# A change to a kernel

A Trainium2 kernel in raw Bass. Each change is traced through the code before it is run; then its result is given, and at the end why.

## The inputs

From the reference program:

~~~python
D_MODEL = 1024
BATCH = 1
SEQ = 256
DEPTH = 1
DEC_BATCH = 1
DEC_SEQ = 512
PAST_LEN = 128
N_META = 16
EPS = 1e-6
D_FF = 2816
SSD_D_INNER = D_MODEL
SSD_HEADDIM = 64
SSD_HEADS = SSD_D_INNER // SSD_HEADDIM
SSD_GROUPS = 4
SSD_STATE = 128
SSD_CONV = 5
SSD_CHUNK = 128
SSD_GN = SSD_GROUPS * SSD_STATE
SSD_CONV_DIM = SSD_D_INNER + 2 * SSD_GN
HG_WIDTH = D_MODEL
HG_HEADDIM = 128
HG_HEADS = HG_WIDTH // HG_HEADDIM
HG_CHUNK = 64
IN_WIDTHS = (SSD_D_INNER, SSD_CONV_DIM, 2 * SSD_HEADS, HG_WIDTH, 2 * HG_WIDTH, HG_WIDTH, HG_WIDTH, 2 * D_MODEL)
IN_COLS = sum(IN_WIDTHS)
kernel_name = 'hybrid_ssd_hgrn2_bidir_encoder'
_drawn_inputs = setup_inputs
def setup_inputs(seed: int = 0) -> dict:
    key = jax.random.key(seed)
    ks = jax.random.split(key, 26)
    nrm = lambda k, shape, scale: jax.random.normal(k, shape, jnp.float32) * scale
    gain = lambda k, shape: 1.0 + 0.05 * jax.random.normal(k, shape, jnp.float32)
    dt0 = jnp.exp(jax.random.uniform(ks[0], (DEPTH, 2, SSD_HEADS), jnp.float32, np.log(1e-3), np.log(1e-1)))
    return {
        'x_prompt': nrm(ks[1], (BATCH, SEQ, D_MODEL), 1.0),
        'x_sample': nrm(ks[2], (DEC_BATCH, DEC_SEQ, D_MODEL), 1.0),
        'meta_tokens': nrm(ks[3], (N_META, D_MODEL), 1.0),
        'ffn1_norm': gain(ks[4], (DEPTH, D_MODEL)),
        'ffn1_w_gate_up': nrm(ks[5], (DEPTH, D_MODEL, 2 * D_FF), D_MODEL ** -0.5),
        'ffn1_w_down': nrm(ks[6], (DEPTH, D_FF, D_MODEL), D_FF ** -0.5),
        'mix_norm': gain(ks[7], (DEPTH, D_MODEL)),
        'w_in': nrm(ks[8], (DEPTH, D_MODEL, IN_COLS), D_MODEL ** -0.5),
        'ssd_conv_w': nrm(ks[9], (DEPTH, SSD_CONV, SSD_CONV_DIM), SSD_CONV ** -0.5),
        'ssd_conv_b': nrm(ks[10], (DEPTH, SSD_CONV_DIM), 0.02),
        'ssd_dt_bias': dt0 + jnp.log(-jnp.expm1(-dt0)),
        'ssd_a_log': jnp.log(jax.random.uniform(ks[11], (DEPTH, 2, SSD_HEADS), jnp.float32, 1.0, 16.0)),
        'ssd_d': gain(ks[12], (DEPTH, SSD_HEADS)),
        'ssd_norm': gain(ks[13], (DEPTH, SSD_D_INNER)),
        'ssd_w_proj': nrm(ks[14], (DEPTH, SSD_D_INNER, D_MODEL), SSD_D_INNER ** -0.5),
        'hg_lb_table': nrm(ks[15], (2, DEPTH + 1, HG_WIDTH), 0.1),
        'hg_norm': gain(ks[16], (DEPTH, HG_WIDTH)),
        'hg_w_proj': nrm(ks[17], (DEPTH, HG_WIDTH, D_MODEL), HG_WIDTH ** -0.5),
        'w_out': nrm(ks[18], (DEPTH, D_MODEL, D_MODEL), D_MODEL ** -0.5),
        'ffn2_norm': gain(ks[19], (DEPTH, D_MODEL)),
        'ffn2_w_gate_up': nrm(ks[20], (DEPTH, D_MODEL, 2 * D_FF), D_MODEL ** -0.5),
        'ffn2_w_down': nrm(ks[21], (DEPTH, D_FF, D_MODEL), D_FF ** -0.5),
        'final_norm': gain(ks[22], (D_MODEL,)),
    }
def setup_inputs(seed=0):
    import zlib
    import numpy as np
    out = dict(_drawn_inputs(seed))
    spreads = {}
    factors = {'ssd_conv_b': 3.891,
     'ssd_d': 5.606,
     'hg_lb_table': 8.0,
     'hg_norm': 4.17,
     'ffn2_norm': 3.323}
    for name, (base, spread) in spreads.items():
        noise = np.random.default_rng([zlib.crc32(name.encode()), seed]).standard_normal(out[name].shape)
        drawn = base * np.exp(spread * noise) if base else spread * noise
        out[name] = __import__('jax').numpy.asarray(drawn.astype(out[name].dtype))
    for name, factor in factors.items():
        out[name] = (out[name] * factor).astype(out[name].dtype)
    return out
~~~

## The kernel

This version passes the check below. Parts that the changes do not touch are left out, as marked.

~~~python
from contextlib import ExitStack
import concourse.bass as bass
from concourse import mybir
P = 128
F32 = mybir.dt.float32
F32R = mybir.dt.float32r
I32 = mybir.dt.int32
ALU = mybir.AluOpType
ACT = mybir.ActivationFunctionType
D = 1024
KT = D // P
D_FF = 2816
N_META, N_P, N_S = 16, 256, 512
NT = N_META + N_P + N_S
NX = N_P + N_S
HEADS, GROUPS, HPG, STATE, PD = 16, 4, 4, 128, 64
# ... lines 17 to 20 left out
PC = 2 * BANK - NT
SPLIT = NT - BANK
Z0, X0, B0, C0, DT0 = 0, D, 2 * D, 2 * D + 512, 3 * D
HQ0 = DT0 + 2 * HEADS
HF0, HI0, HG0, GA0 = HQ0 + D, HQ0 + 3 * D, HQ0 + 4 * D, HQ0 + 5 * D
FF_GROUPS = [(0, 8), (8, 7), (15, 7)]
# ... lines 27 to 30 left out
NC = NX // P
CP = N_P // P
CO_CHUNK = [N_META + P * c + (0 if c < CP else 2 + N_META) for c in range(NC)]
META = NC
FFN_JOBS = sum(2 * n + KT for _, n in FF_GROUPS)
# ... lines 36 to 47 left out
class Tally:
    def __init__(self, eng, sem):
        self.eng, self.sem, self.n, self.stride, self.i, self.start = eng, sem, 0, 0, None, 0
    def add(self, ins):
        ins.then_inc(self.sem, 1)
        self.n += 1
    def wait(self, back=0):
        self.eng.wait_ge(self.sem, lin(self.n - back, self.stride, self.i))
# ... lines 56 to 61 left out
def build(nc, x_prompt, x_sample, meta_tokens, ffn1_norm, ffn1_w_gate_up, ffn1_w_down, mix_norm, w_in,
# ... lines 63 to 65 left out
    with ctx:
        def sb(name, shape, dt=F32, where=ctx):
            return where.enter_context(nc.sbuf_tensor(name, shape, dt))
        def sem(name):
            return ctx.enter_context(nc.semaphore(name))
# ... lines 71 to 77 left out
        ident = sb("ident", [P, P])
# ... lines 79 to 95 left out
        ec_t = sb("ec_t", [P, NC, 2, HEADS])
        drow = sb("drow", [P, HEADS])
        acc = sb("acc", [P, NT])
        sq = [sb(f"sq{s}", [P, NT]) for s in range(2)]
        rs = sb("rs", [P, NT])
        tmp = [sb(f"tmp{s}", [P, NT]) for s in range(2)]
        cw = vec_a[:, 0:(TAPS + 1) * 16].rearrange("p (k t) -> p k t", t=16)
        lbt = vec_a[:, 96:128].rearrange("p (d l t) -> p d l t", d=2, l=2)
        norm_w = {n: vec_b[:, KT * k:KT * (k + 1)] for k, n in enumerate(["ffn1", "mix", "ssd", "hg", "ffn2", "final"])}
        def scope(make):
            with ExitStack() as s:
                return make(lambda name, shape, dt=F32: sb(name, shape, dt, s))
        def ffn_mem(new, t):
# ... lines 109 to 115 stand in the diff
        m_s = scope(lambda new: dict(
            ya=new("ya", [P, KT, NX]), _pad=new("pad_s", [P, KT * N_META]),
            ci=[new(f"ci{s}", [P, CI]) for s in range(2)], ca=new("ca", [P, CO]),
            co=[new(f"co{s}", [P, CO]) for s in range(4)], gw=new("gw", [P, TAPS + 1, 4]), gn=new("gn", [P, 2]),
            gd=new("gd", [P, HPG]), gdt=new("gdt", [P, NC, 2, HPG]), gw_t=new("gw_t", [P, NC + 1, 2, HPG]),
            gcd=new("gcd", [P, NC, 2, HPG]), gec=new("gec", [P, NC, 2, HPG]),
            gah=new("gah", [P, NC, 2, HPG]), gal=new("gal", [P, NC, 2, HPG]),
            xbt=new("xbt", [P, NC + 2, 3 * P]), xw=new("xw", [P, 4, 2 * P]),
            xdt=[[new(f"xdt{s}{d}", [P, 2 * P]) for d in range(2)] for s in range(2)],
            prev=[new(f"prev{d}", [P, NC, 2 * P]) for d in range(2)],
            rh=[new(f"rh{u}", [P, HPG, P], F32R) for u in range(3)],
            rl=[new(f"rl{u}", [P, HPG, P], F32R) for u in range(3)],
            e=[new(f"e{u}", [P, HPG, P]) for u in range(4)]))
        m_a = scope(lambda new: dict(lo=new("ya_lo", [P, KT, NX], F32R), _pad=new("pad_a", [P, KT * N_META]),
                                     hi=new("ya_hi", [P, KT, NX], F32R)))
        m_h = scope(lambda new: dict(
            yb=new("yb", [P, KT, NX]), _pad=new("pad_h", [P, KT * N_META]),
            s=[[new(f"s{a}{d}", [P, NT]) for d in range(2)] for a in range(2)],
            v=[new(f"v{a}", [P, NT]) for a in range(2)], k=new("k", [P, NT]), b=new("b", [P, NT]),
            q=[[new(f"q{c}{d}", [P, NT]) for c in range(4)] for d in range(2)],
            reset=new("reset", [P, NT + 1]), dec=[new(f"dec{d}", [P, 2 * NC]) for d in range(2)],
            lo=new("hlo", [P, 2, 2]), nw=new("hnw", [P, 1]), turn=new("turn", [P, NC]),
            vt=new("vt", [P, NC + 1, P]), kt=[new(f"kt{d}", [P, NC + 1, P]) for d in range(2)],
            prev=[new(f"hprev{d}", [P, 2 * NC, P]) for d in range(2)],
            am=[[new(f"am{s}{d}", [P, P]) for d in range(2)] for s in range(2)]))
# ... lines 141 to 146 stand in the diff
        yoff = m_s["prev"][0]
        zs, ys = [v[:, 0:NX] for v in sq], [v[:, 0:NX] for v in tmp]
        gate, prod = zs, ys
        back = [v[:, 0:NX] for v in (rs, acc)]
        hg, hq = zs, ys
# ... lines 152 to 157 stand in the diff
        vec_in = sem("vec_in")
        const_ok = sem("const_ok")
        vec_mm = sem("vec_mm")
        lb_sub, lb_exp, dec_ok = sem("lb_sub"), sem("lb_exp"), sem("dec_ok")
        vec_ok = sem("vec_ok")
        x_in = [sem(f"x_in{s}") for s in range(2)]
        x_mm = sem("x_mm")
        x_ok = sem("x_ok")
        raw_in = [sem(f"raw_in{s}") for s in range(2)]
        w_hi, w_lo = sem("w_hi"), sem("w_lo")
        dense_done = sem("dense_done")
        slot_free = [sem(f"slot_free{s}") for s in range(2)]
        a_hi_ok, a_ok = sem("a_hi_ok"), sem("a_ok")
        sq_ok, acc_ok = sem("sq_ok"), sem("acc_ok")
        norm_mm, rs_ln, rs_ok = sem("norm_mm"), sem("rs_ln"), sem("rs_ok")
        tmp_ok, xh_ok = sem("tmp_ok"), sem("xh_ok")
        xn_ok = [sem("xn_even"), sem("xn_odd")]
        spill_out, spill_in = sem("spill_out"), sem("spill_in")
        dve_step, act_step, pool_step = sem("dve_step"), sem("act_step"), sem("pool_step")
        dt_exp, dt_ok, dt_mm, dt_tok, dt_sum, dt_dec, dt_all = (
            sem(n) for n in ("dt_exp", "dt_ok", "dt_mm", "dt_tok", "dt_sum", "dt_dec", "dt_all"))
        z_ok, conv_ok, co_ok, tr_mm, tr_ok = (sem(n) for n in ("z_ok", "conv_ok", "co_ok", "tr_mm", "tr_ok"))
        gat_ok, xw_ok, up_mm, up_ok = sem("gat_ok"), sem("xw_ok"), sem("up_mm"), sem("up_ok")
        off_mm, off_ok, yoff_ok = sem("off_mm"), sem("off_ok"), sem("yoff_ok")
        rh_ok, rl_ok, seg_mm, exp_ok = sem("rh_ok"), sem("rl_ok"), sem("seg_mm"), sem("exp_ok")
        cb_mm, cbm_ok, wy_ok = sem("cb_mm"), sem("cbm_ok"), sem("wy_ok")
        xdt_ok, y_mm, yz_ok, ya_ok = sem("xdt_ok"), sem("y_mm"), sem("yz_ok"), sem("ya_ok")
        pa_hi, pa_lo = sem("pa_hi"), sem("pa_lo")
        pm_out, m_in = [sem("pm_out0"), sem("pm_out1")], [sem("m_in0"), sem("m_in1")]
        f_ok, ln_ok, bc_ok, d_ok, e_ok, k_ok, q_ok = (sem(n) for n in ("f_ok", "ln_ok", "bc_ok", "d_ok", "e_ok", "k_ok", "q_ok"))
        ht_mm, ht_ok, kv_mm, kv_ok, a_mm, am_ok, o_mm = (
# ... lines 189 to 195 stand in the diff
        S_UNITS = [(c, d) for c in range(NC) for d in range(2)]
        S_STEPS = [((0, 1, 2), ()), ((3, 4, 5), (0,)), ((6, 7, 8), (1, 2)), ((9, 10, 11), (3,)), ((), (4, 5))]
        Y_STEP = [1, 2, 2, 3, 4, 4]
        def wait(eng, sem_, n, v, G):
            if G[1] is not None or v + n * G[0] > 0:
                eng.wait_ge(sem_, lin(v + n * G[0], n, G[1]))
        H_BANKS = [[(0, -1)], [(1, 3), (1, 11)], [(0, 0), (0, 4), (1, 2), (1, 10)], [(0, 1), (0, 5), (1, 1), (1, 9)],
                   [(0, 2), (0, 6), (1, 8)], [(0, 7), (1, 7)], [(0, 8), (1, 6)], [(0, 9), (1, 5)], [(0, 10)]]
        H_UPD = [v for b in H_BANKS for v in b]
        H_END = [sum(map(len, H_BANKS[:u + 1])) for u in range(len(H_BANKS))]
        X_TILES = [(meta_tokens, 0, N_META, 0)] + [(x_prompt[0], P * c, P, N_META + P * c) for c in range(CP)] + \
            [(x_sample[0], P * c, P, N_META + N_P + P * c) for c in range(NC - CP)]
        FFNS = [(0, f1, 0, ffn1_w_gate_up[0], ffn1_w_down[0]), (J_FF2, f2, N_META, ffn2_w_gate_up[0], ffn2_w_down[0])]
        def ffn_groups(j0):
            out = []
            for n, (f, k) in enumerate(FF_GROUPS):
# ... lines 212 to 216 left out
        def _(sp):
            def load(src, k, s, n=0, i=None):
                if s >= 2:
                    sp.wait_ge(w_lo, lin(s - 1, n, i))
                sp.dma_start(raw[s % 2][:, 0:k, :], src.rearrange("(k p) m -> p k m", p=P)).then_inc(raw_in[s % 2], 16)
# ... lines 222 to 224 left out
            for k in range(TAPS):
                sp.dma_start(f1["va"][16 * k:16 * (k + 1), :], ssd_conv_w[0, k].rearrange("(t p) -> t p", p=P)).then_inc(vec_in, 16)
            sp.dma_start(f1["va"][80:96, :], rows(ssd_conv_b)).then_inc(vec_in, 16)
            sp.dma_start(f1["va"][96:128, :], hg_lb_table.rearrange("d l (t p) -> (d l t) p", p=P)).then_inc(vec_in, 16)
            for k, v in enumerate((ffn1_norm, mix_norm, ssd_norm, hg_norm, ffn2_norm)):
                sp.dma_start(f1["vb"][KT * k:KT * (k + 1), :], rows(v)).then_inc(vec_in, 16)
            sp.dma_start(f1["vb"][5 * KT:6 * KT, :], final_norm.rearrange("(t p) -> t p", p=P)).then_inc(vec_in, 16)
            sp.dma_start(dtb[:, :], ssd_dt_bias.rearrange("a d h -> (d h) a")).then_inc(vec_in, 16)
            sp.dma_start(alog[:, :], ssd_a_log.rearrange("a d h -> (d h) a")).then_inc(vec_in, 16)
            sp.dma_start(drow[:, :], ssd_d.broadcast_to([P, HEADS])).then_inc(vec_in, 16)
            for n, (src, r, k, _) in enumerate(X_TILES):
                if n >= 2:
                    sp.wait_ge(x_mm, n - 1)
                sp.dma_start(f1["io"][n % 2][0:k, :], src[r:r + k, :]).then_inc(x_in[n % 2], 16)
                if n < 2:
                    load(FFNS[0][3][:, D_FF * n:D_FF * n + P], KT, n)
            def ffn(j0, _m, _c0, w_gu, w_down):
                for n, f, k, jg, jd in ffn_groups(j0):
                    first = 1 if jg == 0 else 0
                    with sp.Fori(first, k) as i:
                        load(w_gu[:, at(i, P, f * P)], KT, jg if jg >= 2 else 2, 2, i if jg >= 2 else i - 1)
                        load(w_gu[:, at(i, P, f * P + D_FF)], KT, jg + 1 if jg >= 2 else 3, 2, i if jg >= 2 else i - 1)
                    with sp.Fori(0, KT // 2) as i:
# ... lines 248 to 252 left out
            with sp.Fori(0, GROUPS) as g:
                for c, (off, step) in enumerate(((X0, 2 * P), (X0 + P, 2 * P), (B0, P), (C0, P), (Z0, 2 * P), (Z0 + P, 2 * P))):
                    load(W[:, at(g, step, off)], KT, J_SSD + c, 6, g)
            with sp.Fori(0, KT // 2) as i:
# ... lines 257 to 259 left out
                    load(ssd_w_proj[0][:, at(i, 2 * P, c * P)], KT, J_PA + 2 + c, 4, i)
            with sp.Fori(0, HH // 2) as i:
                for a in range(2):
                    for c, off in enumerate((HF0, HF0 + D, HI0, HQ0, HG0)):
                        load(W[:, at(i, 2 * P, off + a * P)], KT, J_HG + 5 * a + c, 10, i)
            with sp.Fori(0, KT // 2) as i:
                for c in range(2):
                    load(W[:, at(i, 2 * P, GA0 + D + c * P)], KT, J_PB + c, 4, i)
                for c in range(2):
                    load(hg_w_proj[0][:, at(i, 2 * P, c * P)], KT, J_PB + 2 + c, 4, i)
            with sp.Fori(0, KT // 2) as i:
                for c in range(2):
                    load(w_out[0][:, at(i, 2 * P, c * P)], KT, J_WO + c, 2, i)
            ffn(*FFNS[1])
# ... lines 274 to 280 stand in the diff
        @block.tensor
        def _(pe):
            def job(k, hi, lo, c0, off, s, n=0, i=None, ready=None, late=False):
                b = s % 2
                pe.wait_ge(w_lo, lin(s + 1, n, i))
                pe.wait_ge(slot_free[b], lin(s // 2, n // 2, i))
                order = (((whi, hi), (wlo, hi)), ((whi, lo),)) if late else (((whi, hi), (whi, lo), (wlo, hi)),)
                for q, products in enumerate(order):
                    for t in range(k):
                        if ready:
                            if q == 0:
                                pe.wait_ge(ready[0], ready[2] + t)
                            if q == len(order) - 1:
                                low = ready[1]
# ... lines 295 to 298 left out
                        for p, (w, x) in enumerate(products):
                            for u, v in halves(c0):
                                mm = pe.matmul(slot[b][:, PC + u:PC + v], w[b][:, t, :], x[:, t, u + off:v + off],
                                               start=(t == 0 and p == 0 and q == 0),
                                               stop=(t == k - 1 and q == len(order) - 1 and p == len(products) - 1))
                mm.then_inc(dense_done, 1)
            def norm_sum(n, c0):
                pe.wait_ge(acc_ok, 9 * (n + 1))
                for u, v in halves(c0):
                    mm = pe.matmul(aux2[0][:, PC + u:PC + v], ones[:, :], acc[:, u:v], start=True, stop=True)
                mm.then_inc(norm_mm, 1)
            def ffn(j0, m, c0, r, nf):
                for n, f, k, jg, jd in ffn_groups(j0):
                    if n == 0:
                        for c in range(2):
                            job(KT, xh, xl, c0, 0, jg + c, ready=(xh_ok, xn_ok, KT * r + 1), late=(c == 0))
                    with pe.Fori(1 if n == 0 else 0, k) as i:
                        for c in range(2):
                            job(KT, xh, xl, c0, 0, jg + c, 2, i)
                    with pe.Fori(0, KT // 2) as i:
                        for c in range(2):
                            job(k, m["ah"], m["al"], c0, 0, jd + c, 2, i, (a_hi_ok, a_ok, nf + f + 1))
            pe.wait_ge(vec_in, 16 * 16)
            pe.wait_ge(const_ok, 1)
            pe.transpose(aux[0][:, 0:P], f1["va"][:, :], ident[:, :])
            pe.transpose(aux[0][:, P:P + 6 * KT], f1["vb"][:, :], ident[0:6 * KT, 0:6 * KT]).then_inc(vec_mm, 1)
            for n, (_, _, k, _) in enumerate(X_TILES):
# ... lines 326 to 331 stand in the diff
            pe.wait_ge(vec_ok, 1)
            norm_sum(0, 0)
            pe.wait_ge(x_ok, len(X_TILES))
            ffn(0, f1, 0, 0, 0)
            norm_sum(1, 0)
            job(KT, xh, xl, 0, 0, J_DT, ready=(xh_ok, xn_ok, KT + 1), late=True)
            dtf, daf = m_dt[5], m_dt[6]
            def dt_part():
                pe.wait_ge(rs_ln, 2)
                pe.wait_ge(dt_ok, 2)
                for c in range(NC + 1):
                    k, t = (P, N_META + P * c) if c < NC else (N_META, 0)
                    for q, v in enumerate((dtf, daf)):
                        mm = pe.transpose(aux[0][0:k, 64 * c + 32 * q:64 * c + 32 * (q + 1)], v[:, t:t + k], ident[0:32, 0:32])
                mm.then_inc(dt_mm, 1)
# ... lines 347 to 356 left out
            def ssd_turn(G):
                wait(pe, co_ok, 4, 3, G)
                wait(pe, exp_ok, 2 * NC, 0, G)
                for n in range(NC + 2):
# ... lines 361 to 363 left out
                    for q in range(3):
                        mm = pe.transpose(aux[n % 2][0:k, P * q:P * (q + 1)], m_s["co"][q][:, t:t + k], ident[:, :])
                    mm.then_inc(tr_mm, 1)
            def ssd_states(G):
                wait(pe, yz_ok, 2 * NC, 0, G)
                wait(pe, tr_ok, NC + 2, NC + 2, G)
                for n, (d, c) in enumerate(S_UPD):
# ... lines 371 to 375 left out
                    mm = pe.matmul(aux[UP_BANK[n // 2]][:, h:h + 2 * P], m_s["xbt"][0:k, q, 2 * P:3 * P], xws[n][0:k, :],
                                   start=True, stop=True)
                    if n % 2:
                        mm.then_inc(up_mm, 1)
# ... lines 380 to 382 left out
                for c in range(NC):
                    t = CO_CHUNK[c]
                    mm = pe.matmul(aux[2 + c // 4][:, P * (c % 4):P * (c % 4 + 1)], m_s["co"][2][:, t:t + P], m_s["co"][3][:, t:t + P],
                                   start=True, stop=True)
                mm.then_inc(cb_mm, 1)
                for c in range(NC):
# ... lines 389 to 391 left out
                    for d in range(2):
                        if not (d == 1 and c in (CP - 1, NC - 1)):
                            mm = pe.matmul(aux[c % 2][:, 2 * P * d:2 * P * (d + 1)], m_s["co"][3][:, t:t + P], m_s["prev"][d][:, c, :],
                                           start=True, stop=True)
                    mm.then_inc(off_mm, 1)
            def ssd_step(k, G):
# ... lines 398 to 401 left out
                for u in units:
# ... lines 403 to 407 left out
                    for p, v in enumerate((m_s["rh"], m_s["rl"])):
                        mm = pe.matmul(aux[u % 3][:, :], strict[d][:, :], v[u % 3][:, :, :], start=(p == 0), stop=(p == 1))
                    mm.then_inc(seg_mm, 1)
                for c in outs:
# ... lines 412 to 415 left out
                    for q in range(2):
                        h = 2 * P * (c % 2) + P * q
                        pe.matmul(aux[3][:, h:h + P], yoff[:, c, P * q:P * (q + 1)], ident[:, :], start=True, stop=False,
                                  skip_group_check=True)
                        for hh in (2 * q, 2 * q + 1):
                            for d in range(2):
                                mm = pe.matmul(aux[3][PD * (hh % 2):PD * (hh % 2 + 1), h:h + P], m_s["xdt"][c % 2][d][:, PD * hh:PD * (hh + 1)],
                                               m_s["e"][(2 * c + d) % 4][:, hh, :], start=False, stop=(d == 1), skip_group_check=True)
                if outs:
                    mm.then_inc(y_mm, 1)
# ... lines 426 to 449 left out
            last = (GROUPS - 1, None)
            job(KT, xh, xl, N_META, 0, J_PA)
            ssd_step(0, last)
            ssd_step(1, last)
            job(KT, xh, xl, N_META, 0, J_PA + 1)
            for k in range(2, 5):
                ssd_step(k, last)
# ... lines 457 to 463 left out
            def hg_turn(j, i=None):
# ... lines 465 to 468 left out
                for n, (v, blocks) in enumerate(((m_h["v"][s], (0, 1, 2, 3)), (m_h["v"][s], (4, 5, META)),
# ... lines 470 to 473 left out
                    for q, c in enumerate(blocks):
                        k, t = (N_META, 0) if c == META else (P, N_META + P * c)
                        mm = pe.transpose(aux[n % 4][0:k, P * q:P * (q + 1)], v[:, t:t + k], ident[:, :])
                    mm.then_inc(ht_mm, 1)
            def hg_states(j, first, last, i=None):
                pe.wait_ge(ht_ok, lin(6 * j + 6, 12, i))
                for u in range(first, last):
                    if u >= 4:
                        pe.wait_ge(kv_ok, lin(len(H_UPD) * j + H_END[u - 4], 2 * len(H_UPD), i))
                    for q, (d, c) in enumerate(H_BANKS[u]):
                        r0, r1, p = (0, N_META, META) if c < 0 else (64 * (c % 2), 64 * (c % 2) + 64, c // 2)
                        mm = pe.matmul(aux[u % 4][:, P * q:P * (q + 1)], m_h["kt"][d][r0:r1, p, :], m_h["vt"][r0:r1, p, :],
                                       start=True, stop=True)
                    mm.then_inc(kv_mm, 1)
            def hg_outputs(j, i=None):
                def within(p):
# ... lines 490 to 494 left out
                    for d in range(2):
                        mm = pe.matmul(aux[1 - p % 2][:, P * d:P * (d + 1)], m_h["q"][d][2][:, t:t + P], m_h["q"][d][1][:, t:t + P],
                                       start=True, stop=True)
                    mm.then_inc(a_mm, 1)
                pe.wait_ge(q_ok, lin(4 * (j + 1), 8, i))
                within(0)
                for p in range(NC):
# ... lines 502 to 504 left out
                    out = aux2[1][:, 2 * P + P * p:2 * P + P * (p + 1)]
# ... lines 506 to 508 left out
                    for u in range(2):
                        c, t = 2 * p + u, N_META + P * p + 64 * u
                        for d in range(2):
                            if d == 1 and c in (2 * CP - 1, 2 * NC - 1):
                                continue
                            mm = pe.matmul(out[:, 64 * u:64 * u + 64], m_h["prev"][d][:, c, :], m_h["q"][d][0][:, t:t + 64],
                                           start=False, stop=True, skip_group_check=True)
                    mm.then_inc(o_mm, 1)
            def hg_sums(j, i=None):
                pe.wait_ge(osq_ok, lin(j + 1, 2, i))
                for u, v in halves(N_META):
                    mm = pe.matmul(aux2[0][:, PC + u:PC + v], ones[:, :], osq[:, u - N_META:v - N_META], start=True, stop=True)
                mm.then_inc(os_mm, 1)
# ... lines 522 to 537 left out
            hg_step(HH - 2)
            job(KT, xh, xl, N_META, 0, J_PB)
            hg_turn(HH - 1)
            hg_states(HH - 1, 0, len(H_BANKS))
            hg_outputs(HH - 1)
            job(KT, xh, xl, N_META, 0, J_PB + 1)
            hg_sums(HH - 1)
            for c in range(2, 4):
                job(KT, m_b["hi"], m_b["lo"], N_META, -N_META, J_PB + c, ready=(pa_hi, pa_lo, KT + 1), late=(c == 2))
            with pe.Fori(1, KT // 2) as i:
                gated(J_PB, m_b["hi"], m_b["lo"], (pa_hi, pa_lo, KT + 1), i)
            with pe.Fori(0, KT // 2) as i:
                for c in range(2):
                    job(KT, m_b["mh"], m_b["ml"], N_META, -N_META, J_WO + c, 2, i, (mh_ok, ml_ok, 1))
# ... lines 552 to 564 stand in the diff
            own = Tally(act, act_step)
            def split(s, n=0, i=None):
                act.wait_ge(raw_in[s % 2], lin(16 * (s // 2 + 1), 8 * n, i))
                if s >= 1:
                    act.wait_ge(dense_done, lin(s - 1, n, i))
                act.activation(whi[s % 2][:, :, :], raw[s % 2][:, :, :], ACT.Copy).then_inc(w_hi, 1)
            def read_out(s, n=0, i=None, dst=None, func=ACT.Copy, c0=0):
                act.wait_ge(dense_done, lin(s + 1, n, i))
                act.activation(dst, slot[s % 2][:, PC + c0:], func).then_inc(slot_free[s % 2], 1)
            def rms(r, c0):
                act.preload_act_table_set("natural_log")
                act.wait_ge(norm_mm, r + 1)
                act.activation(rs[:, c0:], aux2[0][:, PC + c0:], ACT.Ln, bias=eps[:, 0:1], scale=1.0 / D).then_inc(rs_ln, 1)
                act.wait_ge(rs_ln, r + 1)
                act.activation(rs[:, c0:], rs[:, c0:], ACT.Exp, scale=-0.5).then_inc(rs_ok, 1)
            def normed(r, c0):
                for t in range(KT):
                    act.wait_ge(tmp_ok, KT * r + t + 1)
                    act.activation(xh[:, t, c0:], nb[t % 4][:, c0:], ACT.Copy).then_inc(xh_ok, 1)
            def square(src, b, r, c0, t, n=0, i=None):
                act.wait_ge(acc_ok, lin(9 * r + t, n, i))
                act.activation(sq[b][:, c0:], src, ACT.Square).then_inc(sq_ok, 1)
            def down(m, c0, s, r, last):
                def pair(s, i, end=False):
                    for c in range(2):
                        if not (end and c == 1):
                            split(s + c + 1, 2, i)
                        if last:
                            act.wait_ge(slot_free[(s + c) % 2], lin((s + c) // 2 + 1, 1, i))
                            t = c if i is not None else KT - 2 + c
                            square(m["h"][:, t, c0:] if i is None else m["h"][:, bass.ds(i * 2 + c, 1), c0:],
# ... lines 596 to 600 left out
                else:
                    with act.Fori(0, KT // 2) as i:
                        pair(s, i)
            def ffn(j0, m, c0, r):
                for n, f, k, jg, jd in ffn_groups(j0):
                    with act.Fori(0, k) as i:
                        split(jg + 1, 2, i)
                        act.wait_ge(slot_free[(jg + 1) % 2], lin((jg + 1) // 2, 1, i))
                        read_out(jg, 2, i, m["t"][:, c0:], ACT.Silu, c0)
                        split(jg + 2, 2, i)
                        act.wait_ge(slot_free[(jg + 1) % 2], lin((jg + 1) // 2 + 1, 1, i))
                        act.activation(m["ah"][:, bass.ds(i, 1), c0:], m["p"][:, c0:], ACT.Copy).then_inc(a_hi_ok, 1)
                    down(m, c0, jd, r, n == len(FF_GROUPS) - 1)
# ... lines 614 to 623 stand in the diff
            rms(1, 0)
            normed(1, 0)
            split(J_DT + 1)
            e = m_dt[1]
            act.wait_ge(slot_free[J_DT % 2], J_DT // 2 + 1)
            own.add(act.activation(e[:, :], m_dt[0][:, :], ACT.Abs))
            own.wait()
            act.activation(e[:, :], e[:, :], ACT.Exp, scale=-1.0).then_inc(dt_exp, 1)
            def dt_decays():
                act.wait_ge(dt_sum, 1)
                act.activation(w_t[:, 0:NC, :, :], aux[1][:, 0:192].rearrange("p (c d h) -> p c d h", d=2, h=HEADS), ACT.Exp).then_inc(dt_dec, 1)
                act.activation(cd_t[:, :, :, :], aux[1][:, 192:384].rearrange("p (c d h) -> p c d h", d=2, h=HEADS), ACT.Exp).then_inc(dt_dec, 1)
                act.activation(w_t[0:N_META, META, 0, :], aux[1][0:N_META, 384:400], ACT.Exp).then_inc(dt_dec, 1)
# ... lines 637 to 640 left out
            def ssd_split(c, G):
                split(J_SSD + 6 * G[0] + c + 1, 6, G[1])
            def ssd_read(c, G):
# ... lines 644 to 651 left out
                b, p = m_s["ci"][c % 2], slot[s % 2][:, PC:]
                own.add(act.activation(b[:, 2:2 + SPLIT], p[:, 0:SPLIT], ACT.Copy))
                own.add(act.activation(b[:, 4 + SPLIT:4 + SPLIT + N_META], p[:, 0:N_META], ACT.Copy))
                act.activation(b[:, 4 + SPLIT + N_META:4 + SPLIT + N_META + N_S], p[:, SPLIT:], ACT.Copy).then_inc(slot_free[s % 2], 1)
            def ssd_turn(G):
                wait(act, xdt_ok, 2 * NC, 0, G)
                for n in range(NC + 2):
                    k = N_META if n < 2 else P
                    wait(act, tr_mm, NC + 2, n + 1, G)
                    act.activation(m_s["xbt"][0:k, n, :], aux[n % 2][0:k, 0:3 * P], ACT.Copy).then_inc(tr_ok, 1)
# ... lines 662 to 695 left out
            def parts(hi, src, ready):
                act.wait_ge(ready, KT)
                for t in range(KT):
                    act.activation(hi[:, t, :], src[:, t, :], ACT.Copy).then_inc(pa_hi, 1)
            def sigmoid(s, c, i=None):
                read_out(s + c, 4, i, gate[c], ACT.Sigmoid, N_META)
            last = (GROUPS - 1, None)
            split(J_PA + 1)
            ssd_step(0, last)
            ssd_step(1, last)
            split(J_PA + 2)
            ssd_step(2, last)
            ssd_step(3, last)
# ... lines 709 to 711 left out
            split(J_PA + 3)
            parts(m_a["hi"], m_s["ya"], ya_ok)
            rms(2, N_META)
            split(J_PA + 4)
            with act.Fori(1, KT // 2) as i:
                split(J_PA + 1, 4, i)
                sigmoid(J_PA, 0, i)
                split(J_PA + 2, 4, i)
                sigmoid(J_PA, 1, i)
                split(J_PA + 3, 4, i)
                split(J_PA + 4, 4, i)
# ... lines 723 to 739 left out
            def hg_read(j, c, i=None):
# ... lines 741 to 745 left out
                dst, func = ((m_h["s"][a][0][:, :], ACT.Sigmoid), (m_h["s"][a][1][:, :], ACT.Sigmoid),
                             (m_h["v"][a][:, :], ACT.Copy), (hq[a], ACT.Silu), (hg[a], ACT.Silu))[c]
                read_out(J_HG + 5 * j + c, 10, i, dst, func, 0 if c < 3 else N_META)
            def hg_turn(j, i=None):
                vt, kt = m_h["vt"], m_h["kt"]
                for n, (dst, c, m) in enumerate(((vt, 0, 0), (vt, 4, 1), (kt[0], 0, 0), (kt[0], 4, 1), (kt[1], 0, 0), (kt[1], 4, 0))):
                    act.wait_ge(ht_mm, lin(6 * j + n + 1, 12, i))
                    k = 4 if c == 0 else 2
                    ins = act.activation(dst[:, c:c + k, :], aux[n % 4][:, 0:P * k].rearrange("p (c k) -> p c k", k=P), ACT.Copy)
                    if m:
                        ins = act.activation(dst[0:N_META, META, :], aux[n % 4][0:N_META, 2 * P:3 * P], ACT.Copy)
                    ins.then_inc(ht_ok, 1)
            def hg_squares(j, i=None):
                act.wait_ge(o_mm, lin(NC * (j + 1), 2 * NC, i))
                act.wait_ge(yb_ok, lin(j, 2, i))
                act.activation(osq, aux2[1][:, PC + N_META:], ACT.Square).then_inc(osq_ok, 1)
            def hg_rms(j, i=None):
                act.preload_act_table_set("natural_log")
                act.wait_ge(os_mm, lin(j + 1, 2, i))
                act.activation(osq, aux2[0][:, PC + N_META:], ACT.Ln, bias=eps[:, 0:1], scale=1.0 / P).then_inc(ors_ln, 1)
                act.wait_ge(ors_ln, lin(j + 1, 2, i))
                act.activation(osq, osq, ACT.Exp, scale=-0.5).then_inc(ors_ok, 1)
            def hg_step(j, i=None, scan=True):
                n, s = j + 1, J_HG + 5 * (j + 1)
                split(s + 1, 10, i)
# ... lines 771 to 774 left out
                split(s + 2, 10, i)
                hg_read(n, 1, i)
                split(s + 3, 10, i)
# ... lines 778 to 782 left out
                split(s + 4, 10, i)
# ... lines 784 to 787 left out
                split(s + 5, 10, i)
# ... lines 789 to 798 left out
            split(J_PB + 1)
# ... lines 800 to 803 left out
            split(J_PB + 2)
# ... lines 805 to 807 left out
            split(J_PB + 3)
            def merged(c, i):
                act.wait_ge(mg_ok, lin(c + 1, 2, i))
                act.activation(m_b["mh"][:, c:c + 1, :] if i is None else m_b["mh"][:, bass.ds(i * 2 + c, 1), :], prod[c], ACT.Copy).then_inc(mh_ok, 1)
            parts(m_b["hi"], m_h["yb"], yb_ok)
            split(J_PB + 4)
            merged(0, None)
            merged(1, None)
            with act.Fori(1, KT // 2) as i:
                split(J_PB + 1, 4, i)
                sigmoid(J_PB, 0, i)
                split(J_PB + 2, 4, i)
                sigmoid(J_PB, 1, i)
                split(J_PB + 3, 4, i)
                split(J_PB + 4, 4, i)
                merged(0, i)
                merged(1, i)
            down(f2, N_META, J_WO, 3, True)
            rms(3, N_META)
            normed(2, N_META)
            ffn(J_FF2, f2, N_META, 4)
# ... lines 829 to 838 stand in the diff
            def one(ins):
                own.add(ins)
                own.wait()
            def squares_sum(r, c0, b, t, n=0, i=None):
                dve.wait_ge(sq_ok, lin(KT * (r if r < 2 else r - 1) + t + 1, n, i))
                dve.wait_ge(acc_ok, lin(9 * r + 1 + t, n, i))
                dve.tensor_tensor(acc[:, c0:], acc[:, c0:], sq[b][:, c0:], ALU.add).then_inc(acc_ok, 1)
            def clear_sum(r, used):
                dve.wait_ge(*used)
                dve.memset(acc[:, :], 0.0).then_inc(acc_ok, 1)
            def normed(h, w, r, q, c0):
                dve.wait_ge(rs_ok, r + 1)
                def low(t):
                    dve.wait_ge(xh_ok, KT * q + t + 1)
                    dve.tensor_tensor(xl[:, t, c0:], nb[t % 4][:, c0:], xh[:, t, c0:].bitcast(F32), ALU.subtract).then_inc(xn_ok[1], 1)
                for t in range(KT):
                    if t >= 4:
                        dve.wait_ge(xn_ok[t % 2], KT // 2 * q + t // 2 - 1)
                    dve.scalar_tensor_tensor(nb[t % 4][:, c0:], h[:, t, c0:], norm_w[w][:, t:t + 1], rs[:, c0:],
                                             ALU.mult, ALU.mult).then_inc(tmp_ok, 1)
# ... lines 859 to 861 left out
            def down(m, c0, s, r, last, scale):
                with dve.Fori(0, KT // 2) as i:
                    for c in range(2):
# ... lines 865 to 867 left out
                        dve.scalar_tensor_tensor(hm, slot[j % 2][:, PC + c0:], scale, hm, ALU.mult, ALU.add).then_inc(slot_free[j % 2], 1)
                        if last:
                            squares_sum(r, c0, c, c, 2, i)
            def ffn(j0, m, c0, r, nf):
                for n, f, k, jg, jd in ffn_groups(j0):
                    with dve.Fori(0, k) as i:
# ... lines 874 to 877 left out
                        dve.tensor_tensor(m["p"][:, c0:], m["t"][:, c0:], slot[b][:, PC + c0:], ALU.mult).then_inc(slot_free[b], 1)
# ... lines 879 to 882 left out
                    last = n == len(FF_GROUPS) - 1
                    if last:
                        clear_sum(r, (norm_mm, r))
                    down(m, c0, jd, r, last, 0.5)
            dve.memset(acc[:, :], 0.0).then_inc(acc_ok, 1)
            dve.wait_ge(vec_mm, 1)
            own.add(dve.tensor_copy(vec_a[:, :], aux[0][:, 0:P]))
            one(dve.tensor_copy(vec_b[:, :], aux[0][:, P:P + 6 * KT]))
            one(dve.tensor_tensor(lbs[:, 0], lbt[:, :, 0, :], lbt[:, :, 1, :], ALU.max))
            for q in range(2):
                ins = dve.tensor_tensor(lbs[:, 1 + q], lbt[:, :, q, :], lbs[:, 0], ALU.subtract)
                if q == 0:
                    own.add(ins)
            ins.then_inc(lb_sub, 1)
            dve.wait_ge(lb_exp, 2)
            own.add(dve.tensor_scalar(aneg[:, :], aneg[:, :], -1.0, None, ALU.mult))
            one(dve.tensor_tensor(lbs[:, 3], lbs[:, 1], lbs[:, 2], ALU.add))
            one(dve.reciprocal(lbs[:, 3], lbs[:, 3]))
            one(dve.tensor_tensor(lb[:, :, :], lbs[:, 1], lbs[:, 3], ALU.mult))
            dve.tensor_scalar(oml[:, :, :], lb[:, :, :], -1.0, 1.0, ALU.mult, ALU.add).then_inc(vec_ok, 1)
            dve.wait_ge(vec_ok, 1)
# ... lines 904 to 912 stand in the diff
            dx, e, s, s2, poly, dtf, daf = m_dt
            dve.wait_ge(spill_out, 16)
            dve.wait_ge(tmp_ok, 2 * KT)
            dve.wait_ge(dense_done, J_DT + 1)
            dve.tensor_scalar(dx[:, :], slot[J_DT % 2][0:32, PC:], dtb[:, 0:1], None, ALU.add).then_inc(slot_free[J_DT % 2], 1)
            clear_sum(2, (norm_mm, 2))
            for b in range(2):
                dve.memset(m_s["ci"][b][:, :], 0.0).then_inc(z_ok, 1)
            dve.wait_ge(dt_exp, 1)
            one(dve.tensor_scalar(s2[:, :], e[:, :], 2.0, None, ALU.add))
            one(dve.reciprocal(s[:, :], s2[:, :]))
            one(dve.tensor_tensor(s[:, :], e[:, :], s[:, :], ALU.mult))
            one(dve.tensor_tensor(s2[:, :], s[:, :], s[:, :], ALU.mult))
# ... lines 926 to 982 left out
            def ssd_states(G):
                for n, (d, c) in enumerate(S_UPD):
# ... lines 985 to 1040 left out
            def weighted(G):
# ... lines 1042 to 1044 left out
                for q in range(2):
                    one(dve.tensor_tensor(rs[:, N_META:], ys[q], ys[q], ALU.mult))
                    wait(dve, acc_ok, 2, 9 * 2 + 1 + q, G)
                    dve.tensor_tensor(acc[:, N_META:], acc[:, N_META:], rs[:, N_META:], ALU.add).then_inc(acc_ok, 1)
                    wait(dve, acc_ok, 2, 9 * 2 + 2 + q, G)
                    ya = some(m_s["ya"].rearrange("p t n -> p n t"), 2, 1, G, q).rearrange("p n t -> p t n")
                    dve.tensor_scalar(ya, ys[q], m_s["gn"][:, q:q + 1], None, ALU.mult).then_inc(ya_ok, 1)
            first, last = (0, None), (GROUPS - 1, None)
# ... lines 1053 to 1071 left out
            for k in range(5):
                decays(k, last)
                gates(S_STEPS[k][1], last)
                masked(k, last)
            weighted(last)
# ... lines 1077 to 1082 left out
            with dve.Fori(0, KT // 2) as i:
                own.enter(i, 2)
                for c in range(2):
# ... lines 1086 to 1090 left out
                    dve.tensor_tensor(prod[c], gate[c], slot[j % 2][:, PC + N_META:], ALU.mult).then_inc(slot_free[j % 2], 1)
# ... lines 1092 to 1147 left out
            def hg_states(j, first, last, i=None):
# ... lines 1149 to 1153 left out
                for u, q, (d, c) in ((u, q, v) for u in range(first, last) for q, v in enumerate(H_BANKS[u])):
# ... lines 1155 to 1178 left out
            def hg_out(j, i=None):
# ... lines 1180 to 1185 left out
                one(dve.scalar_tensor_tensor(yj, aux2[1][:, PC + N_META:], m_h["nw"][:, 0:1], osq, ALU.mult, ALU.mult))
# ... lines 1187 to 1212 left out
            with dve.Fori(0, KT // 2) as i:
                for c in range(2):
# ... lines 1215 to 1218 left out
                    dve.tensor_tensor(prod[c], gate[c], slot[j % 2][:, PC + N_META:], ALU.mult).then_inc(slot_free[j % 2], 1)
                    dve.wait_ge(slot_free[j % 2], lin(j // 2 + 1, 2, i))
                    dve.wait_ge(m_in[c], lin(16, 16, i))
                    dve.tensor_tensor(prod[c], prod[c], back[c], ALU.add).then_inc(mg_ok, 1)
                    dve.wait_ge(mg_ok, lin(c + 1, 2, i))
                    dve.wait_ge(mh_ok, lin(c + 1, 2, i))
                    t = bass.ds(i * 2 + c, 1)
                    dve.tensor_tensor(m_b["ml"][:, t, :], prod[c], m_b["mh"][:, t, :].bitcast(F32), ALU.subtract).then_inc(ml_ok, 1)
            clear_sum(3, (mg_ok, KT))
            dve.wait_ge(spill_in, 16)
            down(f2, N_META, J_WO, 3, True, 1.0)
            normed(f2["h"], "ffn2", 3, 2, N_META)
            ffn(J_FF2, f2, N_META, 4, D_FF // P)
            dve.wait_ge(rs_ok, 5)
            for t in range(KT):
                h = f2["h"][:, t, N_META:]
# ... lines 1235 to 1244 stand in the diff
            def low(s, n=0, i=None):
                pool.wait_ge(w_hi, lin(s + 1, n, i))
                pool.tensor_tensor(wlo[s % 2][:, :, :], raw[s % 2][:, :, :], whi[s % 2][:, :, :].bitcast(F32), ALU.subtract).then_inc(w_lo, 1)
            pool.memset(ident[:, :], 0.0)
            pool.memset(ones[:, :], 1.0)
            pool.memset(eps[:, :], EPS)
            own.add(pool.memset(incl[0][:, :], 1.0))
            own.wait()
            sel = lambda out, fill, op, mult, step, base: own.add(pool.affine_select(
                out=out, in_=out, compare_op=op, fill=fill, base=base, pattern=[[step, P]], channel_multiplier=mult))
            own.wait()
            sel(ident[:, :], 1.0, ALU.not_equal, 1, -1, 0)
            for d in range(2):
# ... lines 1258 to 1285 left out
            pool.dma_start(h_spill, f1["h"][:, :, N_META:]).then_inc(spill_out, 16)
# ... lines 1287 to 1289 left out
            def ssd_weighted(G):
                wait(pool, gat_ok, 2, 2, G)
                wait(pool, up_mm, len(S_UPD) // 2, 0, G)
                for n, (d, c) in enumerate(S_UPD):
# ... lines 1294 to 1327 left out
            last = (GROUPS - 1, None)
            for k in range(4):
                decays(k, last)
                if k == 1:
                    low(J_PA + 1)
                steps(k, last)
# ... lines 1334 to 1378 left out
            pool.dma_start(f2["h"][:, :, N_META:], h_spill).then_inc(spill_in, 16)
# ... lines 1380 to 1386 left out
def kernel(**inputs):
# ... lines 1388 to 1397 left out
    for n, shape in enumerate(_OUTS):
# ... lines 1399 to 1402 left out
~~~

## The check

Each version is built for the chip and then run in the instruction-level simulator with its race detector on. The run must end, and the outputs must be finite and agree with the reference within bounds. A version can fail by a data race, a semaphore race, a deadlock, NaN or inf, wrong values, a read of memory that it has not written, or a refusal by the build. The simulator fills memory that was never written with NaN and refuses most reads of bytes that still belong to an earlier tile. The race detector takes semaphore waits and drains, with what follows from them, as order. Queue order serves between TensorE's matmuls and transposes, except in the row-tile case below; on another engine it does not order a compute instruction's write after an earlier compute instruction's read, whatever the distance. It also counts as data races, when nothing orders them, two engines on one PSUM bank and 32-partition quadrant, reads included; two matmuls from different row tiles of one tiling mode into one bank and quadrant; and two Pool instructions in which different Q7 cores both read or both write the same 16 partitions, the cores being counted from each operand's start partition. A wait on an engine's compute instruction covers its earlier compute instructions. Most reads of SBUF or PSUM bytes last written under another tensor's name are refused, padding included.

## Change 1, to the kernel above

~~~diff
--- before.py
+++ after.py
@@ -109,7 +109,7 @@
             return dict(h=new(f"h{t}", [P, KT, NT]), t=new(f"gate{t}", [P, NT]), p=new(f"prod{t}", [P, NT]),
                         ah=new(f"ah{t}", [P, 8, NT], F32R), al=new(f"al{t}", [P, 8, NT], F32R),
                         io=[new(f"io{t}_{s}", [P, D]) for s in range(2)],
-                        va=new(f"va{t}", [P, P]), vb=new(f"vb{t}", [6 * KT, P]))
+                        xs=new(f"xs{t}", [P, 2, D]), va=new(f"va{t}", [P, P]), vb=new(f"vb{t}", [6 * KT, P]))
         f1 = scope(lambda new: ffn_mem(new, 1))
         f2 = scope(lambda new: ffn_mem(new, 2))
         m_dt = scope(lambda new: [new(f"dtw{k}", [2 * HEADS, NT]) for k in range(7)])
@@ -141,6 +141,7 @@
         m_b = scope(lambda new: dict(lo=new("yb_lo", [P, KT, NX], F32R), _pad=new("pad_b", [P, KT * N_META]),
                                      hi=new("yb_hi", [P, KT, NX], F32R), mh=new("mh", [P, KT, NX], F32R),
                                      ml=new("ml", [P, KT, NX], F32R)))
+        x_sq = f1["xs"].rearrange("p s (t k) -> p s t k", k=P)
         nb = tmp + sq
         xws = [m_s["xw"][:, n, :] for n in range(4)] + [m_s["co"][n // 3][:, 2 * P * (n % 3):2 * P * (n % 3 + 1)] for n in range(6)]
         cbm = m_s["prev"][1].rearrange("p c (d t) -> p d c t", d=2)
@@ -152,6 +153,7 @@
         dif, osq = rs, acc[:, 0:NX]
         slot = [ctx.enter_context(nc.psum_tensor(f"slot{s}", [P, 2 * BANK], F32)) for s in range(2)]
         aux2 = [ctx.enter_context(nc.psum_tensor(f"aux{s}", [P, 2 * BANK], F32)) for s in range(2)]
+        out_ps = slot + aux2
         aux = [aux2[b // 2][:, BANK * (b % 2):BANK * (b % 2 + 1)] for b in range(4)]
         h_spill = nc.dram_tensor("h_spill", (P, KT, NX), F32, kind="Internal").ap()
         m_spill = nc.dram_tensor("m_spill", (KT, P, NX), F32, kind="Internal").ap()
@@ -189,7 +191,7 @@
             sem(n) for n in ("ht_mm", "ht_ok", "kv_mm", "kv_ok", "a_mm", "am_ok", "o_mm"))
         osq_ok, os_mm, ors_ln, ors_ok, yb_ok = (sem(n) for n in ("osq_ok", "os_mm", "ors_ln", "ors_ok", "yb_ok"))
         mg_ok, mh_ok, ml_ok = sem("mg_ok"), sem("mh_ok"), sem("ml_ok")
-        out_mm, out_ok = sem("out_mm"), sem("out_ok")
+        out_mm, out_ok = sem("out_mm"), [sem("out_ok0"), sem("out_ok1")]
         out_done = [sem("out_done0"), sem("out_done1")]
         S_UPD = [(0, META), (0, META + 1), (1, 1), (1, 5), (0, 0), (1, 4), (0, 2), (1, 3), (0, 3), (0, 4)]
         UP_BANK = [2, 3, 0, 1, 2]
@@ -274,7 +276,7 @@
             for c in range(NC):
                 dst = y_prompt[0] if c < CP else y_sample[0]
                 r = P * c if c < CP else P * (c - CP)
-                sp.wait_ge(out_ok, c + 1)
+                sp.wait_ge(out_ok[c % 2], c // 2 + 1)
                 sp.dma_start(dst[r:r + P, :], f2["io"][c % 2][:, :]).then_inc(out_done[c % 2], 16)
             for s in range(2):
                 sp.wait_ge(out_done[s], 16 * (NC // 2))
@@ -326,6 +328,7 @@
                 pe.wait_ge(x_in[n % 2], 16 * (n // 2 + 1))
                 if n >= 2:
                     pe.wait_ge(x_ok, n - 1)
+                    pe.wait_ge(sq_ok, n - 1)
                 for t in range(KT):
                     mm = pe.transpose(slot[n % 2][:, P * t:P * t + k], f1["io"][n % 2][0:k, P * t:P * (t + 1)], ident[0:k, 0:k])
                 mm.then_inc(x_mm, 1)
@@ -552,13 +555,18 @@
             norm_sum(3, N_META)
             ffn(J_FF2, f2, N_META, 2, D_FF // P)
             norm_sum(4, N_META)
-            pe.wait_ge(tmp_ok, 4 * KT)
-            for c in range(NC):
-                if c >= 2:
-                    pe.wait_ge(out_ok, c - 1)
+            for t in range(KT):
+                pe.wait_ge(tmp_ok, 3 * KT + t + 1)
+                for c in range(4):
+                    u = N_META + P * c
+                    mm = pe.transpose(out_ps[c][:, P * t:P * (t + 1)], f2["h"][:, t, u:u + P], ident[:, :])
+                    if t == KT - 1:
+                        mm.then_inc(out_mm, 1)
+            for c in range(4, NC):
+                pe.wait_ge(out_ok[c % 2], (c - 4) // 2 + 1)
                 for t in range(KT):
                     u = N_META + P * c
-                    mm = pe.transpose(slot[c % 2][:, P * t:P * (t + 1)], f2["h"][:, t, u:u + P], ident[:, :])
+                    mm = pe.transpose(out_ps[c % 4][:, P * t:P * (t + 1)], f2["h"][:, t, u:u + P], ident[:, :])
                 mm.then_inc(out_mm, 1)
         @block.scalar
         def _(act):
@@ -614,10 +622,12 @@
             act.wait_ge(lb_sub, 1)
             act.activation(lbs[:, 1:3, :, :], lbs[:, 1:3, :, :], ACT.Exp).then_inc(lb_exp, 1)
             act.activation(aneg[:, :], alog[:, :], ACT.Exp).then_inc(lb_exp, 1)
-            act.wait_ge(x_ok, len(X_TILES))
-            for t in range(KT):
-                square(f1["h"][:, t, :], t % 2, 0, 0, t)
-            split(0)
+            for n, (_, _, k, _) in enumerate(X_TILES):
+                if n == 0:
+                    split(0)
+                act.wait_ge(x_mm, n + 1)
+                act.activation(x_sq[:, n % 2, :, 0:k], slot[n % 2][:, :].rearrange("p (t k) -> p t k", k=P)[:, :, 0:k],
+                               ACT.Square).then_inc(sq_ok, 1 + (n == len(X_TILES) - 1))
             rms(0, 0)
             normed(0, 0)
             ffn(0, f1, 0, 1)
@@ -829,10 +839,9 @@
             rms(4, N_META)
             for c in range(1, NC, 2):
                 act.wait_ge(out_mm, c + 1)
-                act.wait_ge(out_ok, c)
                 if c >= 2:
                     act.wait_ge(out_done[c % 2], 16 * (c // 2))
-                act.activation(f2["io"][c % 2][:, :], slot[c % 2][:, :], ACT.Copy).then_inc(out_ok, 1)
+                act.activation(f2["io"][c % 2][:, :], out_ps[c % 4][:, :], ACT.Copy).then_inc(out_ok[1], 1)
         @block.vector
         def _(dve):
             own = Tally(dve, dve_step)
@@ -904,9 +913,13 @@
             for n, (_, _, k, t) in enumerate(X_TILES):
                 dve.wait_ge(x_mm, n + 1)
                 dve.tensor_copy(f1["h"][:, :, t:t + k], slot[n % 2][:, :].rearrange("p (t k) -> p t k", k=P)[:, :, 0:k]).then_inc(x_ok, 1)
+                if n == 0:
+                    dve.wait_ge(acc_ok, 1)
+                last = n == len(X_TILES) - 1
+                dve.wait_ge(sq_ok, n + 1 + last)
+                dve.tensor_reduce(acc[:, t:t + k], x_sq[:, n % 2, :, 0:k].rearrange("p t k -> p k t"), mybir.AxisListType.X,
+                                  ALU.add).then_inc(acc_ok, 1 + last)
             dve.wait_ge(x_ok, len(X_TILES))
-            for t in range(KT):
-                squares_sum(0, 0, t % 2, t)
             normed(f1["h"], "ffn1", 0, 0, 0)
             ffn(0, f1, 0, 1, 0)
             normed(f1["h"], "mix", 1, 1, 0)
@@ -1235,10 +1248,9 @@
                 dve.scalar_tensor_tensor(h, h, norm_w["final"][:, t:t + 1], rs[:, N_META:], ALU.mult, ALU.mult).then_inc(tmp_ok, 1)
             for c in range(0, NC, 2):
                 dve.wait_ge(out_mm, c + 1)
-                dve.wait_ge(out_ok, c)
                 if c >= 2:
                     dve.wait_ge(out_done[c % 2], 16 * (c // 2))
-                dve.tensor_copy(f2["io"][c % 2][:, :], slot[c % 2][:, :]).then_inc(out_ok, 1)
+                dve.tensor_copy(f2["io"][c % 2][:, :], out_ps[c % 4][:, :]).then_inc(out_ok[0], 1)
         @block.gpsimd
         def _(pool):
             own = Tally(pool, pool_step)
~~~

### Trace

1. Hunks in order.
- `ffn_mem` gains `xs` [P, 2, D] in f1 and f2: 8192 bytes per partition.
- `x_sq` is a view of `f1["xs"]`, [P, 2, 8, 128].
- `out_ps = slot + aux2`: four PSUM tensors of two banks each.
- `out_ok` becomes two semaphores, for even and odd chunks.
- SP waits `out_ok[c % 2]` at `c // 2 + 1`.
- PE adds a wait on `sq_ok` in the input transposes.
- PE's final transposes: chunks 0 to 3 run t-outer into four PSUM tensors, then chunks 4 and 5.
- ACT squares each input tile from `slot[n % 2]` into `x_sq`; `split(0)` moves ahead of the first square.
- ACT's output copy drops `act.wait_ge(out_ok, c)` and reads `out_ps`.
- DVE reduces `x_sq` into `acc` per tile and drops eight `squares_sum`.
- DVE's output copy drops its `out_ok` wait.

2. Space. The new f scope: h 25088, t and p 6272, ah and al 50176, io 8192, xs 8192, va 512, vb 512, in all 98944 bytes. `m_h` shares the region by scope: yb 24576, pad 512, sixteen [P, NT] tensors 50176, reset 3140, vt 3584, kt 7168, hprev 12288, am 2048, over 103000. The larger scope already exists, so the peak need not rise.

3. Counts at the input. X_TILES has 1 + 2 + 4 = 7 entries. `sq_ok` gets 1 for n = 0..5 and 2 for n = 6, total 8 = KT. `acc_ok` gets 1 from the memset, 6 from n = 0..5, 2 from n = 6, total 9, which is what `pe.wait_ge(acc_ok, 9 * (n + 1))` wants for n = 0. DVE waits `sq_ok` at n + 1 + last: 1, ..., 6, 8. These agree, so later users that count from 9 and KT are not shifted.

4. Is there a deadlock at the input? ACT waits `x_mm` n + 1; PE for tile n waits `x_ok` n - 1 and `sq_ok` n - 1. For n = 2 that is copy 0 and square 0, both needing only `x_mm` 1. `split(0)` needs `raw_in[0]`, whose load SP issues straight after tile 0. DVE's preamble needs `lb_exp` 2, which ACT issues earlier than its squares. Nothing circles.

5. Does PE overwrite `slot` too early? Tile 2 goes to `slot[0]` after `x_ok` 1 (copy 0 complete) and `sq_ok` 1 (square 0 complete). Both readers of `slot[0]` are covered. At n = 6, `x_ok` 5 and `sq_ok` 5 cover copy 4 and square 4. The added wait does this work.

6. Two readers of one slot: what orders them against each other? DVE runs
`dve.wait_ge(x_mm, n + 1)` then `dve.tensor_copy(f1["h"][:, :, t:t + k], slot[n % 2]...)`.
ACT runs
`act.wait_ge(x_mm, n + 1)` then `act.activation(x_sq[:, n % 2, :, 0:k], slot[n % 2]..., ACT.Square)`.
Both read columns P*t .. P*t + k for t = 0..7, so both of the slot's banks, on all 128 partitions.
For n = 0: DVE's earlier waits are `vec_mm`, `lb_exp` 2, `vec_ok` and, for its own instructions, `dve_step`. These order ACT's exponentials before the copy, not the square, which is issued later. ACT's earlier waits are `lb_sub` and, in `split(0)`, `raw_in`; neither names the copy. So copy 0 and square 0 are free to run together.
For n = 3: the copy has behind it `sq_ok` 3 from the reduce of tile 2, hence squares 0 to 2 only. Square 3 has `x_mm` 4, which carries `x_ok` 2 and `sq_ok` 2, hence copies 0 and 1. Copy 3 and square 3 stay unordered.
For n = 6: the copy has `sq_ok` 6 (squares 0 to 5), the square has `x_mm` 7 with `x_ok` 5 (copies 0 to 4). Unordered again.
The reduce's own wait on `sq_ok` n + 1 comes after the copy on DVE's queue and cannot hold the copy back.

7. Does a pair of reads count? The check says two engines on one PSUM bank and 32-partition quadrant, reads included. The Trainium skill's page on PSUM says the same of the chip: ScalarE reading with VectorE reading one bank and quadrant raises `PSUM_COLLISION`, and the readers can get wrong data. The pair exists for all seven tiles; even tile 0, with k = 16, reads 128 partitions? No: the transposed tile puts the feature dimension on partitions, so its output has 128 partitions and 16 columns per block, and the reads do span every quadrant. This is a fault.

8. Reuse of `x_sq`. Square n writes half n % 2, which the reduce of tile n - 2 reads. Square 2 waits `x_mm` 3, and PE's tile 2 waited `x_ok` 1, `sq_ok` 1. `x_ok` 1 is copy 0, and reduce 0 follows copy 0 on DVE; nothing states that reduce 0 has finished. Reduce 0 signals only `acc_ok`, which ACT does not wait on here. So square 2 may write half 0 while reduce 0 reads it. With n = 4, `x_ok` 3 is copy 2, and reduce 2 follows it, the same gap. A second race, in SBUF.

9. `acc` writes. The memset is ordered by `dve.wait_ge(acc_ok, 1)` at n = 0. Each reduce writes disjoint columns t..t + k, covering 0..784 in all. The reduce over the rearranged innermost axis of eight tiles gives [P, k], legal in form; operands are fp32 SBUF.

10. Output side. PE at t waits `tmp_ok` 3*8 + t + 1: 24 come from three `normed` calls and one per t from the final scaling, so h[:, t] is ready. `aux2[0]` was last read by `rms(4, ...)`, which precedes `rs_ok` 5 and therefore the scaling; `slot` was last read by the down pass on DVE, before it. Chunk 4 waits `out_ok[0]` 1 (chunk 0 read out of `out_ps[0]`), chunk 5 waits `out_ok[1]` 1. DVE and ACT read different PSUM tensors, while PE writes others. `io[c % 2]` has one writer each, guarded by `out_done`. SP's count for c = 4 is `out_ok[0]` 3. Clean.

11. Weighing. The unordered pair of PSUM reads in step 6 is present for every tile on every schedule, and is met at the first tile; step 8's race comes later in the same loop and is of the same class. Values would likely come out right in a quiet run, the counts agree, and nothing blocks. The forecast is that the race detector stops this version, first on ACT's square against DVE's copy in `slot[0]`.

Verdict before the run: it fails with a data race (chance of passing: 4 in 100).

### Result

The version failed with a data race.

~~~text
PsumBankConflict: PSUM bank conflict (core 0): DVE READ(slot0) and the earlier Activation READ(slot0) both use PSUM bank 0, partitions 0-31, and nothing orders them: the earlier instruction is Activation instruction #4 and engine DVE is only synchronized with Activation instructions through #2.
Prior Instruction I-6635 : ACT Activation wait:S[x_mm]>=1 out=[dt.float32@xs1_set:[[2048, 128], [128, 8], [1, 16]]] in=[dt.float32@slot0_set:[[1024, 128], [128, 8], [1, 16]], 0, 1, 0] func=ActivationFunctionType.Square  update:S[sq_ok]++1
Current Instruction I-8119 : DVE TensorCopy wait:S[x_mm]>=1 out=[dt.float32@h1_set:[[6272, 128], [784, 8], [1, 16]]] in=[dt.float32@slot0_set:[[1024, 128], [128, 8], [1, 16]]]  update:S[x_ok]++1
~~~

## Trying a fix

Step 6 found it for tile 0. The message's Activation instruction #4 is the square of `slot0` and its DVE TensorCopy is copy 0; both wait only `x_mm` >= 1. DVE is ordered only through Activation #2, likely the second `lb_exp` exponential, so bank 0's readers may meet.

~~~diff
--- before.py
+++ after.py
@@ -626,5 +626,5 @@
                 if n == 0:
                     split(0)
-                act.wait_ge(x_mm, n + 1)
+                act.wait_ge(x_ok, n + 1)
                 act.activation(x_sq[:, n % 2, :, 0:k], slot[n % 2][:, :].rearrange("p (t k) -> p t k", k=P)[:, :, 0:k],
                                ACT.Square).then_inc(sq_ok, 1 + (n == len(X_TILES) - 1))
~~~

Square n now follows copy n, which itself waited `x_mm` n + 1. Since `x_ok` n + 1 covers DVE's earlier reduce n - 1, square n also follows reduce n - 2, closing step 8's `x_sq` race. Copy n needs only square n - 1, through that reduce, so no circle forms. Totals of `sq_ok` and `acc_ok` stay 8 and 9. The remaining risk is a hidden fault in the output half or left-out lines, which step 10 makes small. Chance of passing: 88 in 100.

The patched version passed the check.

The run confirms that the one wait clears the check; the patched version was not run on a chip. It is a cure: ACT still reads `slot`, but only once the DVE copy has finished. It gives up overlapping square n with copy n, and also, beyond what the `x_sq` halves need, square n with reduce n - 1. The output hunks passed along with it, but no run tested them alone.

## Why change 1 failed

The check decides it, and the PSUM page agrees: two engines on one bank and 32-partition quadrant conflict, reads included, so sharing a wait on the producer is not enough. Before the change ACT squared `f1["h"]` in SBUF after `x_ok`, so the DVE copy had no rival reader. On a chip, overlapping reads raise `PSUM_COLLISION`, and the page measured mostly wrong data for the colliding readers.

The trace in hindsight. The forecast was right. Step 6 decided it, by listing what each engine had already waited for at tiles 0, 3 and 6.

Step 7 is false where it says "reads 128 partitions? No": tile 0's reads do span 128 partitions, as the message's `[1024, 128]` shows and as the step's own next clause says.

Step 8's second race is real by the code: square 2 rewrites half 0 of `x_sq`, and the last DVE instruction that its waits cover is copy 0, not reduce 0. The failing run stopped earlier, so no message shows it.

The failing run stopped before step 10's output side; the patched version keeps those lines unchanged and passed, which bears step 10 out.

To carry over. When a change makes two engines read one PSUM bank and 32-partition quadrant, check that a wait, or what follows from one, orders the two reads against each other, since a shared wait on the producer does not. When the new reader fills a two-slot buffer, check also that its write is ordered after the consumer of the slot's previous use.
